# A change to a kernel

A Trainium2 kernel in Tile. Each change is traced through the code before it is run; then its result is given, and at the end why.

## The inputs

From the reference program:

~~~python
D_MODEL = 1024
BATCH = 1
SEQ = 512
DEPTH = 2
DA_HEADS = 4
DA_QK_DIM = 64
DA_V_DIM = 2 * DA_QK_DIM
DA_ROT_DIM = DA_QK_DIM // 4
ROPE_THETA = 500000.0
Q_BLOCK = 128
RET_HEADS = 4
RET_QK_DIM = 32
RET_V_DIM = 2 * RET_QK_DIM
RET_THETA = 10000.0
RET_CHUNK = 128
POOL_GROUPS = 4
POOL_DIM = 64
POOL_WINDOWS = (2, 4, 8, 16)
DA_WIDTH = DA_HEADS * DA_V_DIM
RET_WIDTH = RET_HEADS * RET_V_DIM
POOL_WIDTH = POOL_GROUPS * POOL_DIM
MIX_WIDTH = DA_WIDTH + RET_WIDTH + POOL_WIDTH
SPLIT_SIZES = (DA_HEADS * 2 * DA_QK_DIM, DA_HEADS * 2 * DA_QK_DIM, DA_WIDTH,
               RET_HEADS * RET_QK_DIM, RET_HEADS * RET_QK_DIM, RET_WIDTH, RET_WIDTH,
               POOL_WIDTH)
IN_WIDTH = 2560
D_FF = 2816
CONV_WIDTH = 3
EPS = 1e-6
HEAD_DIM = 64
N_HEADS_TOTAL = D_MODEL // HEAD_DIM
N_SB_HEADS = N_HEADS_TOTAL // 4
DIL_GROUPS = ((128, 1), (512, 4), (2048, 16))
N_DIL_GROUPS = len(DIL_GROUPS)
HEADS_PER_GROUP = (N_HEADS_TOTAL - N_SB_HEADS) // N_DIL_GROUPS
def setup_inputs(seed=0):
    out = dict(first_inputs(seed))
    for name, value in second_inputs(seed + 1).items():
        if name != "x":
            out[name + "_2"] = value
    return out
def setup_inputs(seed=0):
    import zlib
    import numpy as np
    out = dict(_drawn_inputs(seed))
    spreads = {}
    factors = {'norm_ffn1_2': 4.159, 'norm_mix_2': 3.731, 'norm_ffn2_2': 4.237}
    for name, (base, spread) in spreads.items():
        noise = np.random.default_rng([zlib.crc32(name.encode()), seed]).standard_normal(out[name].shape)
        drawn = base * np.exp(spread * noise) if base else spread * noise
        out[name] = __import__('jax').numpy.asarray(drawn.astype(out[name].dtype))
    for name, factor in factors.items():
        out[name] = (out[name] * factor).astype(out[name].dtype)
    return out
~~~

## The kernel

This version passes the check below. Parts that the changes do not touch are left out, as marked.

~~~python
import math
from contextlib import ExitStack
import ml_dtypes
import numpy as np
import concourse.bass as bass
import concourse.tile as tile
from concourse import mybir
from concourse._compat import with_exitstack
F32 = mybir.dt.float32
F32R = mybir.dt.float32r
BF = mybir.dt.bfloat16
AF = mybir.ActivationFunctionType
OP = mybir.AluOpType
AX = mybir.AxisListType.X
L = 2
D = 1024
T = 512
NT = T // 128
KD = D // 128
# ... lines 20 to 23 left out
CHUNK = 1024
# ... lines 25 to 28 left out
class Stream:
# ... lines 30 to 32 left out
        self.specs, self.raw, self.parts = [], {}, {}
# ... lines 34 to 42 left out
    def split_ahead(self):
        while self.split < len(self.specs) and self.split - self.oldest < self.n_split:
            self.load_ahead()
            t = self.raw.pop(self.split)
            hi = self.split_pool.tile([128, CHUNK], F32R, name="whi")
            lo = self.split_pool.tile([128, CHUNK], F32R, name="wlo")
# ... lines 49 to 58 left out
    def release(self, i):
        self.done.add(i)
        del self.parts[i]
        while self.oldest in self.done:
# ... lines 63 to 65 left out
class Block:
    def __init__(self, tc, ctx, a, out):
        self.tc, self.nc, self.a, self.out = tc, tc.nc, a, out
        pool = lambda name, bufs=1, **kw: ctx.enter_context(tc.tile_pool(name=name, bufs=bufs, **kw))
        self.const = pool("const")
        self.keep = pool("keep")
        self.small = pool("small", 4)
        self.gains = pool("gains", 2)
        self.sq = pool("sq", 1)
        raw, parts = pool("wraw", 3), pool("wparts", 4)
        self.psum = pool("psum", 4, space=bass.MemoryType.PSUM)
        ctx.enter_context(tc.manual_schedule())
        self.st = Stream(self.nc, raw, parts, 3, 4)
        self.bg, self.credit = [], 0.0
        self.pending, self.clock = [], 0.0
        self.dense_tag = "a"
        self.n_half = 4
    def tick(self, ns):
        self.clock += ns
        while self.pending and self.pending[0][0] <= self.clock:
            self.pending.pop(0)[2]()
        self.credit += ns
        while self.bg and self.credit > 0:
            try:
                self.credit -= next(self.bg[0])
            except StopIteration:
# ... lines 92 to 97 stand in the diff
                pass
        self.credit = 0.0
    def bank(self, tag, name):
        return self.psum.tile([128, 512], F32, name=name, tag=tag)
    def flip(self):
        self.dense_tag = "b" if self.dense_tag == "a" else "a"
    def split_to(self, hi, lo, src, copy_from=None):
        self.nc.scalar.activation(hi, src, AF.Copy)
        self.nc.vector.tensor_sub(lo, src, hi.bitcast(F32))
    def rstd(self, out, ss, n):
        w = ss.shape[-1]
        self.nc.gpsimd.tensor_scalar(out, ss, 1.0 / n, EPS, op0=OP.mult, op1=OP.add)
        self.nc.gpsimd.tensor_tensor(out, out, self.mhalf[:, :w], op=OP.pow)
    def load_gain(self, src):
        g = self.gains.tile([128, D], F32, name="gain")
        self.nc.sync.dma_start(g, bass.AP(tensor=src.tensor, offset=src.offset, ap=[[0, 128], [1, D]]))
        return g
    def mm3a(self, ps, w, h, first, last):
        mm = self.nc.tensor.matmul
        mm(ps, w[0], h[0], start=first, stop=False)
        mm(ps, w[0], h[1], start=False, stop=False)
        mm(ps, w[1], h[0], start=False, stop=last)
    def mm3b(self, ps, h, w, first, last):
        mm = self.nc.tensor.matmul
        mm(ps, h[0], w[0], start=first, stop=False)
        mm(ps, h[0], w[1], start=False, stop=False)
        mm(ps, h[1], w[0], start=False, stop=last)
    def square_sum(self, acc, src, scale=1.0):
        s = self.sq.tile([128, 512], BF, name="sqs")
        self.nc.scalar.activation(s, src, AF.Square, scale=scale, accum_out=acc)
# ... lines 128 to 136 left out
    def scaled_rows(self, t, r, gain):
        parts = []
        for n in range(2):
            xn = self.small.tile([128, 512], F32, name="xn", bufs=4)
# ... lines 141 to 144 left out
    def to_h(self, t, parts, tag):
        nc = self.nc
        for n in range(2):
            p = self.psum.tile([128, 4, 128], F32, name="ph", tag=tag)
            for j in range(4):
                nc.tensor.transpose(p[:, j, :], parts[n][:, j * 128:(j + 1) * 128], self.ident)
            hi = self.H[0][:, 4 * n:4 * n + 4, t * 128:(t + 1) * 128]
            lo = self.H[1][:, 4 * n:4 * n + 4, t * 128:(t + 1) * 128]
# ... lines 153 to 162 left out
    def fm(self, evacs, halves=False):
        tag = self.dense_tag
        blocks = []
        n = self.n_half if halves else 0
        if halves and n < len(evacs):
            self.fm(evacs[:n], True)
            return self.fm(evacs[n:])
        groups = [evacs] if halves else [[e] for e in evacs]
        for group in groups:
            got = []
            for e in group:
                if not halves:
                    got.append((self.st.take(), self.bank(tag, "pa"), e))
            if halves:
                for h in range(2):
                    self.flush(2 * h + 1)
                    for j, e in enumerate(group):
                        if h == 0:
                            got.append((self.st.take(), self.bank(tag, "pa"), e))
                        (i, w), ps, _ = got[j]
                        c = slice(h * 256, (h + 1) * 256)
                        self.fm_block(ps, w, c, 256)
                        if h == 1:
                            self.st.release(i)
                            got[j][2](ps)
            else:
                for (i, w), ps, e in got:
                    self.fm_block(ps, w, slice(0, 512), 512)
                    self.st.release(i)
                    e(ps)
# ... lines 193 to 197 left out
    def tm(self, nk, width, rows, evac, tag, tail=0):
        per = CHUNK // width
        n_chunks = nk // per
        head = max(0, n_chunks - tail)
        ps = [self.psum.tile([128, width], F32, name="pb", tag=tag) for _ in range(NT)]
        def one(w, k, t):
            j = k % per
            wk = [x[:, j * width:(j + 1) * width] for x in w]
            self.mm3b(ps[t], rows(k, t), wk, k == 0, k == nk - 1)
            self.tick(MM3 * width / 512)
        for c in range(head):
            i, w = self.st.take()
            for k in range(c * per, (c + 1) * per):
                for t in range(NT):
                    one(w, k, t)
            self.st.release(i)
        if head == n_chunks:
            for t in range(NT):
                evac(t, ps[t])
            return
        got = [self.st.take() for _ in range(head, n_chunks)]
        for t in range(NT):
            for c, (i, w) in enumerate(got):
                for k in range((head + c) * per, (head + c + 1) * per):
                    one(w, k, t)
                if t == NT - 1 and c < 1:
                    self.st.release(i)
            evac(t, ps[t])
        for i, w in got[1:]:
            self.st.release(i)
    def finish(self, nk, rows, gain, scale=None, post=None, final=False):
# ... lines 229 to 231 left out
        first, last = self.dense_tag, ("b" if self.dense_tag == "a" else "a")
# ... lines 233 to 236 left out
        def part0(t, ps):
# ... lines 238 to 244 left out
        def part1(t, ps):
            if post is None:
                x = self.X[:, t, 512:]
                nc.vector.scalar_tensor_tensor(x, ps, scale, x, op0=OP.mult, op1=OP.add)
# ... lines 249 to 253 left out
            def add():
                for n, src in ((0, y0[t]), (1, ps)):
                    x = self.X[:, t, n * 512:(n + 1) * 512]
                    nc.vector.scalar_tensor_tensor(src, src, ys[t][:, 3:4], post[:, n * 512:(n + 1) * 512],
                                                   op0=OP.mult, op1=OP.mult)
                    nc.vector.tensor_add(x, x, src)
                    if n == 0:
                        self.x_ready(t, 0, ss[t])
                normed(t)
            self.later(1600, t, add)
        def normed(t):
            self.x_ready(t, 1, ss[t])
            r = self.x_rstd(ss[t])
            def rows_of_h():
                parts = self.scaled_rows(t, r, gain)
                if final:
                    for n in range(2):
                        nc.sync.dma_start(self.out[0, t * 128:(t + 1) * 128, n * 512:(n + 1) * 512], parts[n])
# ... lines 272 to 278 stand in the diff
        self.dense_tag = last
        self.n_half = 4
        if final:
            self.flush(NT)
    def begin(self, gain):
        nc = self.nc
        self.new_h()
        for t in range(NT):
            nc.sync.dma_start(self.X[:, t], self.a["x"][0, t * 128:(t + 1) * 128])
        rows = {}
        def chain(t):
            ss = self.small.tile([128, 2], F32, name="ss", tag="ss", bufs=8)
            for n in range(2):
                self.x_ready(t, n, ss)
            rows[t] = self.scaled_rows(t, self.x_rstd(ss), gain)
        def turn(t):
            self.to_h(t, rows.pop(t), "b")
# ... lines 296 to 301 left out
    def mlp(self, conv, next_gain, final, post=None):
        nc = self.nc
        hid = (self.phase.tile([128, KF, T], F32R, name="hid_hi"), self.phase.tile([128, KF, T], F32R, name="hid_lo"))
        acts = {}
        def put(f, h):
            nc.scalar.activation(hid[0][:, f], h, AF.Copy)
# ... lines 308 to 318 left out
        def conv_gelu(i, ps):
            f, val = divmod(i, 2)
            cw, cb = conv
            c = self.phase.tile([128, 512], F32, name="cv", tag="act", bufs=3)
            nc.scalar.activation(c, ps, AF.Identity, bias=cb[:, i:i + 1], scale=cw[:, 2, i:i + 1])
            for j, s in ((1, 1), (0, 2)):
                nc.vector.scalar_tensor_tensor(c[:, s:], ps[:, :T - s], cw[:, j, i:i + 1], c[:, s:],
                                               op0=OP.mult, op1=OP.add)
# ... lines 327 to 329 left out
            else:
                g = acts.pop(f)
# ... lines 332 to 334 left out
        self.fm(e[:4], halves=True)
        self.fm(e[4:])
        self.flip()
        rows = lambda k, t: [x[:, k, t * 128:(t + 1) * 128] for x in hid]
        self.finish(KF, rows, next_gain, scale=0.5, post=post, final=final)
    def mlp1(self, l, next_gain, final):
        nc, a = self.nc, self.a
        cw = self.phase.tile([128, 3, 2 * KF], F32, name="cw")
        cb = self.phase.tile([128, 2 * KF], F32, name="cb")
        nc.sync.dma_start(cw, a["conv_w"][l])
        nc.sync.dma_start(cb, a["conv_b"][l])
        post = a["norm_mlp_post"][l]
        self.mlp((cw, cb), next_gain, final, post)
    def ffn(self, l, next_gain, final):
        self.mlp(None, next_gain, final)
    def scratch(self, name):
        return self.phase.tile([128, 512], F32, name=name, tag="scr", bufs=self.n_scr)
    def rope(self, out, ps, mask, cos, sin):
        nc = self.nc
        sh = self.scratch("sh")
        nc.vector.stream_shuffle(sh, ps, mask)
        nc.vector.tensor_mul(out, ps, cos)
        nc.gpsimd.tensor_mul(sh, sh, sin)
        nc.gpsimd.tensor_add(out, out, sh)
    ROPE16 = [i ^ 8 if i < 16 else i for i in range(32)]
    ROPE32 = [i ^ 16 for i in range(32)]
    def fm_parts(self, tag, bufs):
        return [self.phase.tile([128, T], F32R, name=f"{tag}_{s}", tag=tag, bufs=bufs) for s in ("hi", "lo")]
    def load_masks(self):
# ... lines 364 to 370 stand in the diff
            at += width
    def mix1(self, l, next_gain, final):
# ... lines 373 to 443 stand in the diff
        units = [(h, t) for h in range(4) for t in range(NT)]
        e, at, rec, o = {}, {}, {}, {}
        def scores(h, t):
            n = 128 * (t + 1)
            q, k = fm[f"q{h}"], fm[f"k{h}"]
            if t == 0:
                rec[h] = self.small.tile([128, NT, 2], F32, name="rec", bufs=3)
            st = self.small.tile([128, 8], F32, name="st")
            es = []
            for m in range(2):
                p = slice(64 * m, 64 * m + 64)
                ps = self.bank(self.bg_tag, "psc")
                d = ps[:, n - 128:n]
                nc.tensor.matmul(d, self.ident_bf, self.causal_qk, start=True, stop=False, skip_group_check=True)
                nc.tensor.matmul(ps[:, :n], q[p, n - 128:n], k[p, :n], start=False, stop=True, skip_group_check=True)
                nc.vector.reduce_max(st[:, m:m + 1], ps[:, :n], axis=AX, negate=True)
                es.append((ps, self.scratch("e")))
            nc.vector.tensor_scalar(st[:, 2:4], st[:, 0:2], 0.125, None, op0=OP.mult)
            for m in range(2):
                ps, x = es[m]
                nc.scalar.activation(x[:, :n], ps[:, :n], AF.Exp, bias=st[:, 2 + m:3 + m], scale=0.125,
                                     accum_out=st[:, 4 + m:5 + m])
            r = rec[h][:, t]
            nc.vector.reciprocal(r, st[:, 4:6])
            nc.vector.scalar_tensor_tensor(st[:, 6:7], r[:, 1:2], st[:, 4:5], neglam, op0=OP.mult, op1=OP.mult)
            x0, x1 = es[0][1], es[1][1]
            nc.vector.scalar_tensor_tensor(x0[:, :n], x1[:, :n], st[:, 6:7], x0[:, :n], op0=OP.mult, op1=OP.add)
            e[h, t] = x0
        def turn(h, t):
            n = 128 * (t + 1)
            x = e.pop((h, t))
            ps = self.bank(self.bg_tag, "pat")
            for b in range(t + 1):
                nc.tensor.transpose(ps[:, b * 128:(b + 1) * 128], x[:, b * 128:(b + 1) * 128], self.ident)
            y = self.scratch("at")
            nc.scalar.activation(y[:, :n], ps[:, :n], AF.Copy)
            at[h, t] = y
        def values(h, t):
            y = at.pop((h, t))
            if t == 0:
                o[h] = self.psum.tile([128, NT, 128], F32, name="po", tag=self.bg_tag)
            for b in range(t + 1):
                nc.tensor.matmul(o[h][:, t], y[:, b * 128:(b + 1) * 128], v[:, b, h * 128:(h + 1) * 128],
                                 start=b == 0, stop=b == t)
        def norm(h):
            x = self.scratch("on").rearrange("p (t d) -> p t d", t=NT)
            nc.vector.tensor_mul(x, o.pop(h), rec[h][:, :, 0:1].to_broadcast([128, NT, 128]))
            s = self.scratch("osq").rearrange("p (t d) -> p t d", t=NT)
            nc.gpsimd.tensor_mul(s, x, x)
            ms = self.small.tile([128, 2, NT], F32, name="oms")
            nc.vector.reduce_sum(ms[:, 0], s, axis=AX)
            self.rstd(ms[:, 1], ms[:, 0], 128)
            nc.gpsimd.tensor_mul(x, x, ms[:, 1, :, None].to_broadcast([128, NT, 128]))
            return x
        def store(h, x):
# ... lines 499 to 504 stand in the diff
            if i < len(units):
                scores(*units[i])
                yield 1500
            if 1 <= i <= len(units):
                turn(*units[i - 1])
                yield 1500
            if 2 <= i <= len(units) + 1:
                h, t = units[i - 2]
                values(h, t)
                if t == NT - 1:
                    normed[h] = norm(h)
                yield 1500
            if i >= 4:
                h, t = units[i - 4]
                if t == NT - 1:
                    store(h, normed.pop(h))
                    yield 1000
    def split_scaled(self, dst, ps, col):
# ... lines 523 to 561 stand in the diff
            x = self.scratch("rc").rearrange("p (g d) -> p g d", g=8)
            nc.vector.tensor_add(x, ps, st[:, 1, :, None].to_broadcast([128, 8, 64]))
            s = self.scratch("rsq").rearrange("p (g d) -> p g d", g=8)
# ... lines 565 to 586 stand in the diff
                g = 2 * c + s
                p = slice(64 * s, 64 * s + 64)
                for b in range(NT):
                    src = u[:, b, g * 64:(g + 1) * 64]
                    nc.tensor.matmul(ps[p, b * 128:(b + 1) * 128], src, band[:, int(b > 0), g],
                                     start=b == 0, stop=True, skip_group_check=True)
                for b in range(NT - 1):
# ... lines 594 to 618 stand in the diff
        self.neg_tri, self.neg_ones = tri[:, 0], tri[:, 1]
        rope = ph.tile([128, 2, T], F32, name="rope")
        load(rope, a["c_rope16"])
        nc.scalar.preload_act_table_set("natural_log_exp_and_others")
        v = ph.tile([128, NT, 6, 3, 64], F32, name="v")
        nc.gpsimd.memset(v[:, :, :, 1], 1.0)
        v_sb = ph.tile([128, NT, 256], F32, name="v_sb")
        fm = {}
        new_fm = lambda name: ph.tile([128, T], F32, name="fm" + name, tag="fm", bufs=17)
        def dil(name):
            def evac(ps):
                fm[name] = new_fm(name)
                self.rope(fm[name], ps, self.ROPE16, rope[:, 0], rope[:, 1])
            return evac
        def plain(name, scale):
            def evac(ps):
                fm[name] = new_fm(name)
                nc.scalar.activation(fm[name], ps, AF.Copy, scale=scale)
            return evac
        def v_rows(g):
            def rows(k, t):
                return [self.tokens(x[:, k], g, t) for x in self.H]
            return rows
        def to_v(g):
            def evac(t, ps):
                nc.scalar.activation(v[:, t, 2 * g:2 * g + 2, 0::2], ps.rearrange("p (a b d) -> p a b d", a=2, b=2), AF.Copy)
            return evac
        def to_vsb(t, ps):
            nc.scalar.activation(v_sb[:, t], ps, AF.Copy)
        o_dil = (ph.tile([128, 2, T], F32R, name="od_hi"), ph.tile([128, 2, T], F32R, name="od_lo"))
# ... lines 649 to 655 left out
        self.fm([dil(n) for n in ("q1", "q3", "q5", "k1", "k3", "k5")])
# ... lines 657 to 661 left out
        self.drain()
# ... lines 663 to 683 left out
        rows = lambda k, t: [x[:, t * 128:(t + 1) * 128] for x in y[k]]
        self.finish(KD, rows, next_gain, scale=1.0, final=final)
# ... lines 686 to 688 left out
    def dilated(self, half, fm, v, o_dil):
        nc = self.nc
        done = {}
        for s in range(2):
# ... lines 693 to 697 left out
            mm = lambda out, lhsT, rhs, first: nc.tensor.matmul(out, lhsT, rhs, start=first, stop=True,
                                                                skip_group_check=True)
            rows = [q[0][:, n * 128:(n + 1) * 128] for n in range(4)]
# ... lines 701 to 750 left out
                    ps = self.psum.tile([128, 4, 128], F32, name="pst", tag=self.bg_tag)
# ... lines 752 to 760 left out
            first = True
            queue = []
            for i in range(len(tiles) + 1):
# ... lines 764 to 766 left out
                if i >= 1:
                    for x, t, g, cols in queue.pop(0):
# ... lines 769 to 771 left out
                        first = False
# ... lines 773 to 777 left out
            lo, hi = slice(0, 64), slice(64, 128)
# ... lines 779 to 785 left out
    def stick(self, fm, v, o_sb):
        nc = self.nc
        mm = lambda out, lhsT, rhs, first: nc.tensor.matmul(out, lhsT, rhs, start=first, stop=True,
                                                            skip_group_check=True)
        for h in range(4):
# ... lines 791 to 813 left out
            for b in range(NT):
                n = T - 128 * b
                x = self.scratch("sw")
                nc.scalar.activation(x[:, :n], z[b], AF.Exp)
                w.append(x[:, :n])
            yield 5000
            if s == 0:
                po = self.bank(self.bg_tag, "pos")
            for b in range(NT):
                mm(po[p, b * 128:], v[:, b, h * 64:(h + 1) * 64], w[b], b == 0)
            if s == 1:
                self.split_to(o_sb[0][:, c], o_sb[1][:, c], po)
            yield 1000
GAIN = {"mix1": "norm_mix_pre", "mlp1": "norm_mlp_pre", "ffn1": "norm_ffn1_2", "mix2": "norm_mix_2", "ffn2": "norm_ffn2_2"}
@with_exitstack
def body(ctx, tc, a, out, stages):
    nc = tc.nc
    B = Block(tc, ctx, a, out)
    for kind, l in stages:
        B.st.specs += [a["w_" + kind][l, i] for i in range(N_CHUNKS[kind])]
    B.ident = B.const.tile([128, 128], F32, name="ident")
    nc.sync.dma_start(B.ident, a["c_ident"])
    B.mhalf = B.const.tile([128, 8], F32, name="mhalf")
    nc.vector.memset(B.mhalf, -0.5)
    B.X = B.const.tile([128, NT, D], F32, name="X")
    gains = [a[GAIN[kind]][l] for kind, l in stages] + [a["norm_final_2"]]
    B.begin(B.load_gain(gains[0]))
    for i, (kind, l) in enumerate(stages):
        with tc.tile_pool(name=f"ph{i}", bufs=1) as B.phase:
# ... lines 843 to 849 stand in the diff
    c["c_ident"] = np.eye(128, dtype=np.float32)
    q, k = i[:, None], i[None, :]
    masked = lambda ok: np.where(ok, 0.0, NEG)
    causal = masked(k <= q)
    resid = masked((k <= q) & (k % 4 == q % 4))
# ... lines 855 to 861 stand in the diff
        half = rot // 2
        inv = np.float32(theta) ** (-np.arange(0, rot, 2, dtype=np.float32) / np.float32(rot))
        ang = (np.arange(T, dtype=np.float32)[None, :] * inv.astype(np.float32)[:, None]).astype(np.float32)
        cos, sin = np.cos(ang.astype(np.float64)), np.sin(ang.astype(np.float64))
        tab = np.zeros((128, 2, T))
        tab[:, 0] = 1.0
        for p in range(128):
            d = p % head
            if d < rot:
                tab[p, 0] = cos[d % half]
# ... lines 872 to 882 stand in the diff
        for first in range(2):
            for t in range(128):
                n = min(t + 1, w) if first == 0 else w
                band[max(0, t - w + 1):t + 1, first, g, t] = 1.0 / n
                band[t, first, g, t] -= 1.0
        for t in range(w - 1):
            prev[128 + t - w + 1:, g, t] = 1.0 / w
    c["c_band"], c["c_bprev"] = band.astype(np.float32), prev.astype(np.float32)
    return c
def tiles_a(w):
    n = w.shape[2] // 128
    return w.reshape(L, KD, 128, n, 128).transpose(0, 3, 2, 1, 4).reshape(L, n, 128, CHUNK)
def tiles_b(w, width):
    per = CHUNK // width
    k, n = w.shape[1] // (128 * per), w.shape[2] // width
    return w.reshape(L, k, per, 128, n, width).transpose(0, 4, 1, 3, 2, 5).reshape(L, n * k, 128, CHUNK)
def arrange(inp):
    a = {}
    for name in ("x", "norm_mix_pre", "norm_mix_post", "lambda_q1", "lambda_k1", "lambda_q2", "lambda_k2",
# ... lines 902 to 915 stand in the diff
    a["w_mlp1"] = np.concatenate([pairs(up[:, :, :FF], up[:, :, FF:]), tiles_b(inp["w_down"], 512)], axis=1)
    for n in ("1", "2"):
        a["w_ffn" + n] = np.concatenate([pairs(inp[f"ffn{n}_w_gate_2"], inp[f"ffn{n}_w_up_2"]),
                                         tiles_b(inp[f"ffn{n}_w_down_2"], 512)], axis=1)
    w = inp["w_in_2"]
    fa, order = tiles_a(w), []
    take = lambda n: order.append(fa[:, n:n + 1])
    for n in (0, 2, 4, 6, 8, 10):
        take(n)
    order += [tiles_b(w[:, :, 1536 + 256 * g:1792 + 256 * g], 256) for g in range(3)]
    for n in (1, 3, 5, 7, 9, 11, 18, 19, 20, 21):
        take(n)
    order.append(tiles_b(w[:, :, 2816:3072], 256))
    for n in range(24, 40):
        take(n)
    both = np.stack([inp["w_proj_dil_2"], inp["w_proj_sb_2"]], axis=1).reshape(L, 2, 2, 128, 4, 2, 128)
    order.append(both.transpose(0, 4, 3, 5, 1, 2, 6).reshape(L, 4, 128, CHUNK))
    a["w_mix2"] = np.concatenate(order + [tiles_b(inp["w_out_2"], 512)], axis=1)
    cw = inp["conv_w"].reshape(L, 3, 2, KF, 128).transpose(0, 4, 1, 3, 2)
    a["conv_w"] = np.ascontiguousarray(cw).reshape(L, 128, 3, 2 * KF)
    cb = inp["conv_b"].reshape(L, 2, KF, 128).transpose(0, 3, 2, 1)
    a["conv_b"] = np.ascontiguousarray(cb).reshape(L, 128, 2 * KF)
    cols = np.zeros((L, 128, 8), np.float32)
    cols[:, :, 0] = inp["diff_subln"]
# ... lines 940 to 946 stand in the diff
    import concourse.bacc as bacc
    from concourse.bass_utils import run_bass_kernel_spmd
    arrays = arrange({k: np.asarray(v) for k, v in inputs.items()})
    nc = bacc.Bacc("TRN2", target_bir_lowering=False, num_devices=1)
    a = {name: nc.dram_tensor(name, x.shape, mybir.dt.from_np(x.dtype), kind="ExternalInput").ap()
         for name, x in arrays.items()}
    out = nc.dram_tensor("out", (1, T, D), F32, kind="ExternalOutput").ap()
    with tile.TileContext(nc) as tc:
# ... lines 955 to 957 left out
~~~

## The check

Each version is built for the chip and then run in the instruction-level simulator with its race detector on. The run must end, and the outputs must be finite and agree with the reference within bounds. A version can fail by a data race, a semaphore race, a deadlock, NaN or inf, wrong values, a read of memory that it has not written, or a refusal by the build. The simulator fills memory that was never written with NaN and refuses most reads of bytes that still belong to an earlier tile. Tile gives a tile its slot at its first write; tiles of one tag take their slots in the order in which the code first writes them, while other ready work may be reordered; a deadlock over slots is found when the kernel is built.

## Change 1, to the kernel above

~~~diff
--- before.py
+++ after.py
@@ -92,6 +92,12 @@
                 self.bg.pop(0)
         if not self.bg:
             self.credit = min(self.credit, 0.0)
+    def until(self, ready):
+        while not ready():
+            try:
+                next(self.bg[0])
+            except StopIteration:
+                self.bg.pop(0)
     def drain(self):
         while self.bg:
             for _ in self.bg.pop(0):
@@ -272,7 +278,7 @@
                 else:
                     self.later(1800 if t < NT - 1 else math.inf, t, lambda: self.to_h(t, parts, first))
             self.later(2300 if post is None else 4300, t, rows_of_h)
-        self.tm(nk, 512, rows, part0, first, tail=2)
+        self.tm(nk, 512, rows, part0, first)
         if not final:
             self.new_h()
         self.tm(nk, 512, rows, part1, last, tail=3 if post is None else 4)
@@ -364,7 +370,7 @@
         self.bg_tag = "b" if self.dense_tag == "a" else "a"
         w = sum(n for _, n in BF_CONSTS)
         t = self.phase.tile([128, w], BF, name="masks")
-        self.nc.sync.dma_start(t, self.a["c_bf"])
+        self.nc.gpsimd.dma_start(t, self.a["c_bf"])
         at = 0
         for name, width in BF_CONSTS:
             setattr(self, name, t[:, at:at + width])
@@ -373,71 +379,71 @@
         nc, a, ph = self.nc, self.a, self.phase
         self.n_scr = 10
         lam_init = 0.8 - 0.6 * math.exp(-0.3 * l)
-        load = nc.sync.dma_start
+        load = nc.gpsimd.dma_start
+        rope_q = ph.tile([128, 2, T], F32, name="rope_q")
+        load(rope_q, a["c_rope_rq"])
+        rope_k = ph.tile([128, 2, T], F32, name="rope_k")
+        load(rope_k, a["c_rope_rk"])
+        rope_da = ph.tile([128, 2, T], F32, name="rope_da")
+        load(rope_da, a["c_rope16"])
         self.load_masks()
-        rope_da = ph.tile([128, 2, T], F32, name="rope_da", tag="rope")
-        load(rope_da, a["c_rope16"])
         lams = ph.tile([128, 4, 64], F32, name="lams")
         for j, name in enumerate(("lambda_q1", "lambda_k1", "lambda_q2", "lambda_k2")):
             s = a[name][l]
             load(lams[:, j], bass.AP(tensor=s.tensor, offset=s.offset, ap=[[0, 128], [1, 64]]))
         cols = ph.tile([128, 8], F32, name="cols")
         load(cols, a["mix_cols"][l])
-        pw = ph.tile([128, 2, 64], F32, name="pw")
-        load(pw, a["pool_w"][l])
+        pw = ph.tile([128, 2, 128], F32, name="pw")
+        nc.gpsimd.memset(pw, 0.0)
+        for s in range(2):
+            p = slice(64 * s, 64 * s + 64)
+            load(pw[p, :, p], a["pool_w"][l, p])
         band = ph.tile([128, 2, 4, 128], F32, name="band")
         load(band, a["c_band"])
         bprev = ph.tile([128, 4, 16], F32, name="bprev")
         load(bprev, a["c_bprev"])
-        decay = ph.tile([128, 4, T], F32, name="decay")
-        load(decay, a["c_decay"])
         post = a["norm_mix_post"][l]
         lam = ph.tile([128, 8], F32, name="lam")
-        nc.vector.tensor_mul(lams[:, 0], lams[:, 0], lams[:, 1])
-        nc.vector.tensor_mul(lams[:, 2], lams[:, 2], lams[:, 3])
-        nc.vector.reduce_sum(lam[:, 0:1], lams[:, 0], axis=AX)
-        nc.vector.reduce_sum(lam[:, 1:2], lams[:, 2], axis=AX)
-        nc.scalar.activation(lam[:, 2:4], lam[:, 0:2], AF.Exp)
-        nc.vector.tensor_sub(lam[:, 4:5], lam[:, 3:4], lam[:, 2:3])
-        nc.vector.tensor_scalar(lam[:, 5:6], lam[:, 4:5], -lam_init, None, op0=OP.add)
         neglam = lam[:, 5:6]
-        nc.vector.tensor_scalar(cols[:, 0:1], cols[:, 0:1], 1.0 - lam_init, None, op0=OP.mult)
+        def lambdas():
+            nc.vector.tensor_mul(lams[:, 0], lams[:, 0], lams[:, 1])
+            nc.vector.tensor_mul(lams[:, 2], lams[:, 2], lams[:, 3])
+            nc.vector.reduce_sum(lam[:, 0:1], lams[:, 0], axis=AX)
+            nc.vector.reduce_sum(lam[:, 1:2], lams[:, 2], axis=AX)
+            nc.scalar.activation(lam[:, 2:4], lam[:, 0:2], AF.Exp)
+            nc.vector.tensor_sub(lam[:, 4:5], lam[:, 3:4], lam[:, 2:3])
+            nc.vector.tensor_scalar(lam[:, 5:6], lam[:, 4:5], -lam_init, None, op0=OP.add)
+            nc.vector.tensor_scalar(cols[:, 0:1], cols[:, 0:1], 1.0 - lam_init, None, op0=OP.mult)
         fm = {}
-        mix_da = [self.fm_parts("mda", 8) for _ in range(4)]
-        v_da = ph.tile([128, NT, 512], F32, name="v_da", tag="v_da")
+        mix = {}
+        v_da = ph.tile([128, NT, 512], F32, name="v_da")
         vg = ph.tile([128, NT, 512], F32, name="vg")
         u = ph.tile([128, NT, 256], F32, name="u")
         def to_fm(name, mask, tab):
             def evac(ps):
-                fm[name] = ph.tile([128, T], F32, name="fm" + name, tag="fm", bufs=10)
-                self.rope(fm[name], ps, mask, tab()[:, 0], tab()[:, 1])
+                fm[name] = ph.tile([128, T], F32, name="fm" + name, tag="fm", bufs=8)
+                self.rope(fm[name], ps, mask, tab[:, 0], tab[:, 1])
             return evac
         def to_tm(dst):
             def evac(t, ps):
                 nc.scalar.activation(dst[:, t], ps, AF.Copy)
             return evac
         h_rows = lambda k, t: [x[:, k, t * 128:(t + 1) * 128] for x in self.H]
-        da = lambda n: to_fm(n, self.ROPE16, lambda: rope_da)
-        self.fm([da("q0"), da("k0"), da("q1"), da("k1")], halves=True)
-        self.tm(KD, 512, h_rows, to_tm(v_da), self.dense_tag)
-        fm_order = (("q2", "k2"), ("q3", "k3"))
-        self.bg.append(self.diff_attention(fm, v_da, neglam, cols[:, 0:1], mix_da))
-        for q, k in fm_order:
-            self.fm([da(q), da(k)])
-        rope_r = ph.tile([128, 2, T], F32, name="rope_r", tag="rope")
-        load(rope_r, a["c_rope32"])
-        ret = lambda n: to_fm(n, self.ROPE32, lambda: rope_r)
-        self.fm([ret("qr"), ret("kr")])
-        self.tm(KD, 512, h_rows, to_tm(vg), self.dense_tag)
-        self.tm(KD, 256, h_rows, to_tm(u), self.dense_tag)
-        self.drain()
-        mix_rp = [self.fm_parts("fm", 10) for _ in range(4)]
-        self.bg.append(self.retention(fm, vg, decay, cols[:, 2:4], mix_rp))
-        self.bg.append(self.pooling(u, band, bprev, pw, cols[:, 4:6], mix_rp))
-        self.drain()
+        da = lambda n: to_fm(n, self.ROPE16, rope_da)
+        dense = self.dense_tag
+        self.fm([to_fm("qr", self.ROPE32, rope_q), to_fm("kr", self.ROPE32, rope_k), da("q0"), da("k0")], halves=True)
+        self.tm(KD, 512, h_rows, to_tm(vg), dense)
+        self.bg.append(self.retention(fm, vg, cols[:, 2:4], mix))
+        self.tm(KD, 256, h_rows, to_tm(u), dense)
+        lambdas()
+        self.bg.append(self.pooling(u, band, bprev, pw, cols[:, 4:6], mix))
+        self.tm(KD, 512, h_rows, to_tm(v_da), dense)
+        self.bg.append(self.diff_attention(fm, v_da, neglam, cols[:, 0:1], mix))
+        self.fm([da(n + str(h)) for h in (1, 2, 3) for n in "qk"])
         def rows(k, t):
-            c = slice(t * 128, (t + 1) * 128)
-            return [x[:, c] for x in (mix_da[k] if k < 4 else mix_rp[k - 4])]
+            k = (k + 4) % KD
+            self.until(lambda: k in mix)
+            return [x[:, t * 128:(t + 1) * 128] for x in mix[k]]
         self.finish(KD, rows, next_gain, post=post, final=final)
     def diff_attention(self, fm, v, neglam, gcol, mix):
         nc = self.nc
@@ -499,6 +505,7 @@
             ps = self.bank(self.bg_tag, "pot")
             for t in range(NT):
                 nc.tensor.transpose(ps[:, t * 128:(t + 1) * 128], x[:, t], self.ident)
+            mix[h] = self.fm_parts("mix", 16)
             self.split_scaled(mix[h], ps, gcol)
         normed = {}
         for i in range(len(units) + 4):
@@ -523,39 +530,50 @@
         nc = self.nc
         nc.scalar.activation(dst[0], ps, AF.Identity, bias=0.0, scale=col)
         nc.vector.scalar_tensor_tensor(dst[1], ps, col, dst[0].bitcast(F32), op0=OP.mult, op1=OP.subtract)
-    def retention(self, fm, vg, decay, gcols, mix):
-        nc = self.nc
+    def retention(self, fm, vg, gcols, mix):
+        nc = self.nc
+        mm = nc.tensor.matmul
+        q, k = fm["qr"], fm["kr"]
         sg = vg[:, :, 256:]
         nc.scalar.activation(sg, sg, AF.Silu)
-        o = [self.psum.tile([128, 2, 4, 64], F32, name=f"pr{j}", tag=self.bg_tag) for j in range(2)]
-        q, k = fm["qr"], fm["kr"]
-        units = [(h, b) for h in range(4) for b in range(NT)]
-        sd, opened = {}, set()
-        def scores(h, b):
+        kt = self.scratch("kt")
+        ps = self.bank(self.bg_tag, "pkt")
+        for b in range(NT):
+            nc.tensor.transpose(ps[:, b * 128:(b + 1) * 128], k[:, b * 128:(b + 1) * 128], self.ident)
+        nc.scalar.activation(kt, ps, AF.Copy)
+        yield 1500
+        sd = []
+        for h in range(4):
             p = slice(32 * h, 32 * h + 32)
-            n = T - 128 * b
-            ps = self.bank(self.bg_tag, "prs")
-            nc.tensor.matmul(ps[:, :n], k[p, b * 128:(b + 1) * 128], q[p, b * 128:], start=True, stop=True)
-            x = self.scratch("sd")
-            nc.vector.tensor_mul(x[:, :n], ps[:, :n], decay[:, h, :n])
-            sd[h, b] = x
-        def values(h, b):
-            x = sd.pop((h, b))
-            for t in range(b, NT):
-                j = t // 2
-                nc.tensor.matmul(o[j][:, t % 2, h], x[:, (t - b) * 128:(t - b + 1) * 128],
-                                 vg[:, b, h * 64:(h + 1) * 64], start=j not in opened, stop=b == t,
-                                 skip_group_check=True)
-                opened.add(j)
-        for i in range(len(units) + 1):
-            if i < len(units):
-                scores(*units[i])
-            if i >= 1:
-                values(*units[i - 1])
-            yield 1000
+            ps = self.psum.tile([128, NT, 128], F32, name="prs", tag=self.bg_tag)
+            for b in range(NT):
+                c = slice(b * 128, (b + 1) * 128)
+                mm(ps[:, b], k[p, c], q[p, c], start=True, stop=True)
+            x = self.scratch("sd").rearrange("p (b t) -> p b t", b=NT)
+            nc.vector.tensor_mul(x, ps, self.keep_kq[:, None, :].to_broadcast([128, NT, 128]))
+            sd.append(x)
+            yield 1500
+        state = self.phase.tile([128, 2, 4, 64], F32, name="state")
+        nc.gpsimd.memset(state, 0.0)
+        pst = self.psum.tile([128, 4, 64], F32, name="pst", tag=self.bg_tag)
         xs = []
         for j in range(2):
-            ps = o[j].rearrange("p t h d -> p (t h) d")
+            o = self.psum.tile([128, 2, 4, 64], F32, name="pr", tag=self.bg_tag)
+            for t in (2 * j, 2 * j + 1):
+                for h in range(4):
+                    mm(o[:, t % 2, h], sd[h][:, t], vg[:, t, h * 64:(h + 1) * 64],
+                       start=t % 2 == 0 and h == 0, stop=t == 0, skip_group_check=True)
+                if t > 0:
+                    mm(o[:, t % 2], q[:, t * 128:(t + 1) * 128], state[:, t % 2], start=False, stop=True,
+                       skip_group_check=True)
+                if t < NT - 1:
+                    mm(pst, kt[:, t * 128:(t + 1) * 128], vg[:, t, :256], start=t == 0, stop=True,
+                       skip_group_check=True)
+                    for h in range(4):
+                        p = slice(32 * h, 32 * h + 32)
+                        nc.vector.tensor_copy(state[p, (t + 1) % 2, h], pst[p, h])
+                yield 2500
+            ps = o.rearrange("p t h d -> p (t h) d")
             st = self.small.tile([128, 4, 8], F32, name="rst", bufs=2)
             nc.vector.reduce_sum(st[:, 0], ps, axis=AX, negate=True)
             nc.vector.tensor_scalar(st[:, 1], st[:, 0], 1.0 / 64, None, op0=OP.mult)
@@ -565,22 +583,25 @@
             nc.gpsimd.tensor_mul(s, x, x)
             nc.vector.reduce_sum(st[:, 2], s, axis=AX)
             self.rstd(st[:, 3], st[:, 2], 64)
-            y = self.scratch("rn")
-            nc.gpsimd.tensor_mul(y.rearrange("p (t c) -> p t c", t=2), x.rearrange("p (t h) d -> p t (h d)", t=2),
+            nc.gpsimd.tensor_mul(s.rearrange("p (t h) d -> p t (h d)", t=2), x.rearrange("p (t h) d -> p t (h d)", t=2),
                                  sg[:, 2 * j:2 * j + 2])
-            y = y.rearrange("p (g d) -> p g d", g=8)
-            nc.vector.tensor_mul(y, y, st[:, 3, :, None].to_broadcast([128, 8, 64]))
+            y = self.scratch("rn").rearrange("p (g d) -> p g d", g=8)
+            nc.gpsimd.tensor_mul(y, s, st[:, 3, :, None].to_broadcast([128, 8, 64]))
             xs.append(y)
-            yield 1000
+            yield 2500
+        yield 5000
         for c in range(2):
             ps = self.bank(self.bg_tag, "prt")
             for t in range(NT):
                 src = xs[t // 2][:, 4 * (t % 2) + 2 * c:4 * (t % 2) + 2 * c + 2]
                 nc.tensor.transpose(ps[:, t * 128:(t + 1) * 128], src.rearrange("p h d -> p (h d)"), self.ident)
-            self.split_scaled(mix[c], ps, gcols[:, c:c + 1])
+            parts = self.fm_parts("mix", 16)
+            self.split_scaled(parts, ps, gcols[:, c:c + 1])
+            mix[4 + c] = parts
             yield 1000
     def pooling(self, u, band, bprev, pw, gcols, mix):
         nc = self.nc
+        pooled = []
         for c in range(2):
             ps = self.bank(self.bg_tag, "ppl")
             for s in range(2):
@@ -594,25 +615,21 @@
                     src = u[:, b, g * 64:(g + 1) * 64]
                     nc.tensor.matmul(ps[p, (b + 1) * 128:(b + 1) * 128 + 16], src, bprev[:, g],
                                      start=False, stop=True, skip_group_check=True)
+                yield 2000
             x = self.scratch("pl")
             nc.scalar.activation(x, ps, AF.Copy)
-            yield 1500
-            py = self.bank(self.bg_tag, "ppy")
-            py2 = self.bank(self.bg_tag, "ppy")
-            for s, q in ((0, py), (1, py2)):
-                p = slice(64 * s, 64 * s + 64)
-                nc.tensor.matmul(q[p], pw[p, c], x[p], start=True, stop=True)
-            for s, q in ((0, py), (1, py2)):
-                p = slice(64 * s, 64 * s + 64)
-                hi, lo = [x[p] for x in mix[2 + c]]
-                nc.scalar.activation(hi, q[p], AF.Identity, bias=0.0, scale=gcols[p, c:c + 1])
-                nc.vector.scalar_tensor_tensor(lo, q[p], gcols[p, c:c + 1], hi.bitcast(F32),
-                                               op0=OP.mult, op1=OP.subtract)
-            yield 1500
+            pooled.append(x)
+        for c in range(2):
+            ps = self.bank(self.bg_tag, "ppy")
+            nc.tensor.matmul(ps, pw[:, c], pooled[c], start=True, stop=True)
+            parts = self.fm_parts("mix", 16)
+            self.split_scaled(parts, ps, gcols[:, c:c + 1])
+            mix[6 + c] = parts
+            yield 2000
     def mix2(self, l, next_gain, final):
         nc, a, ph = self.nc, self.a, self.phase
         self.n_scr = 8
-        load = nc.sync.dma_start
+        load = nc.gpsimd.dma_start
         self.load_masks()
         tri = ph.tile([128, 2, 128], F32, name="tri")
         load(tri, a["c_tri"])
@@ -843,7 +860,7 @@
             f = B.ffn if kind in ("ffn1", "ffn2") else getattr(B, kind)
             f(l, gains[i + 1], i == len(stages) - 1)
 BF_CONSTS = [("ident_bf", 128), ("causal_qk", 128), ("resid_qk", 128), ("window_qk", 256),
-             ("causal_kq", 128), ("resid_kq", 128), ("window_kq", 256), ("strict_kq", 128)]
+             ("causal_kq", 128), ("resid_kq", 128), ("window_kq", 256), ("strict_kq", 128), ("keep_kq", 128)]
 def constants():
     c = {}
     i = np.arange(128)
@@ -855,7 +872,8 @@
     window = np.concatenate([masked(k >= q), causal], axis=1)
     window_t = np.concatenate([causal.T, masked(k >= q).T], axis=1)
     strict_t = masked(k < q).T
-    c["c_bf"] = np.concatenate([np.eye(128), causal, resid, window, causal.T, resid.T, window_t, strict_t],
+    c["c_bf"] = np.concatenate([np.eye(128), causal, resid, window, causal.T, resid.T, window_t, strict_t,
+                                 (k <= q).T],
                                axis=1).astype(ml_dtypes.bfloat16)
     c["c_tri"] = np.stack([-(q >= k).astype(np.float32), -np.ones((128, 128), np.float32)], axis=1)
     def rope(head, rot, theta):
@@ -872,11 +890,11 @@
                 tab[p, 1] = -sin[d % half] if d < half else sin[d % half]
         return tab.astype(np.float32)
     c["c_rope16"] = rope(64, 16, 500000.0)
-    c["c_rope32"] = rope(32, 32, 10000.0)
-    log_g = np.log(1.0 - 2.0 ** (-5.0 - np.arange(4)))
-    diff = np.arange(T)[None, :] - i[:, None]
-    dec = np.where(diff >= 0, np.exp(np.maximum(diff, 0) * log_g[:, None, None]), 0.0) * 32 ** -0.5
-    c["c_decay"] = np.ascontiguousarray(dec.transpose(1, 0, 2)).astype(np.float32)
+    r = rope(32, 32, 10000.0).astype(np.float64)
+    gamma = (1.0 - 2.0 ** (-5.0 - np.arange(4)))[i // 32, None, None]
+    t = np.arange(T)[None, None, :]
+    c["c_rope_rq"] = (r * gamma ** t).astype(np.float32)
+    c["c_rope_rk"] = (r * gamma ** -t.astype(np.float64) * 32 ** -0.5).astype(np.float32)
     band = np.zeros((128, 2, 4, 128))
     prev = np.zeros((128, 4, 16))
     for g, w in enumerate((2, 4, 8, 16)):
@@ -902,14 +920,12 @@
                  "norm_mlp_pre", "norm_mlp_post", "norm_ffn1_2", "norm_mix_2", "norm_ffn2_2", "norm_final_2"):
         a[name] = np.ascontiguousarray(inp[name])
     w = inp["w_in"]
-    fa, order = tiles_a(w), []
-    for h in (0, 1):
+    fa = tiles_a(w)
+    order = [fa[:, 12:14], fa[:, 0:1], fa[:, 4:5], tiles_b(w[:, :, 1792:2304], 512), tiles_b(w[:, :, 2304:], 256),
+             tiles_b(w[:, :, 1024:1536], 512)]
+    for h in (1, 2, 3):
         order += [fa[:, h:h + 1], fa[:, 4 + h:5 + h]]
-    order.append(tiles_b(w[:, :, 1024:1536], 512))
-    for h in (2, 3):
-        order += [fa[:, h:h + 1], fa[:, 4 + h:5 + h]]
-    order += [fa[:, 12:14], tiles_b(w[:, :, 1792:2304], 512), tiles_b(w[:, :, 2304:], 256)]
-    a["w_mix1"] = np.concatenate(order + [tiles_b(inp["w_out"], 512)], axis=1)
+    a["w_mix1"] = np.concatenate(order + [tiles_b(np.roll(inp["w_out"], -512, axis=1), 512)], axis=1)
     def pairs(g, u):
         return np.stack([tiles_a(g), tiles_a(u)], axis=2).reshape(L, 2 * KF, 128, CHUNK)
     up = inp["w_up"]
@@ -940,7 +956,8 @@
     cols[:, :, 2:4] = inp["ret_norm"].reshape(L, 2, 128).transpose(0, 2, 1)
     cols[:, :, 4:6] = inp["pool_scale"].reshape(L, 2, 128).transpose(0, 2, 1)
     a["mix_cols"] = cols
-    a["pool_w"] = np.ascontiguousarray(inp["pool_w"].reshape(L, 2, 2, 64, 64).transpose(0, 2, 3, 1, 4)).reshape(L, 128, 2, 64)
+    pw = inp["pool_w"].reshape(L, 2, 2, 64, 64).transpose(0, 2, 3, 1, 4)
+    a["pool_w"] = np.ascontiguousarray(pw).reshape(L, 128, 2, 64)
     a.update(constants())
     return a
 def kernel(**inputs):
~~~

### Trace

1. The diff, in order.
 - `until` steps `self.bg[0]` until a condition holds.
 - `finish`: the first `tm` loses `tail=2`.
 - `load_masks`, `mix1` and `mix2` move loads from the sync queue to gpsimd.
 - `mix1`: three rope tables get slots of their own. `decay` goes. `pw` becomes [128, 2, 128]. Tag "fm" goes from 10 to 8 slots, and tag "mda" (8 slots) is replaced by tag "mix" (16). Projections are reordered, and `rows` rotates k by 4.
 - `diff_attention.store` makes `mix[h]` late.
 - `retention` becomes chunked, with `kt`, `state` and `pst`.
 - `pooling` uses one block-diagonal matmul per c.
 - Constants: `keep_kq` and the gamma-scaled ropes are added. The order of `w_mix1` and the layout of `pool_w` change.

2. `until` and the removed `drain`. Could `finish` open tag `last` banks while background work still takes them? `first` is the dense tag; background work uses the other. In the first `tm`, k = 0 asks for mix[4], k = 3 for mix[7], k = 4 for mix[0] and k = 7 for mix[3]. mix[3] is set in the final `store`, whose step runs through `split_scaled` to `yield 1000`. Only the generator's end is left, and it takes no bank. The second `tm` starts after that, so this closes.

3. Weight order. The `fm` call takes qr, kr, q0, k0. The host order is `fa[:, 12:14]`, `fa[:, 0:1]`, `fa[:, 4:5]`. Next come vg (1792:2304), u (2304:), v_da (1024:1536), then q1,k1,q2,k2,q3,k3. `n + str(h)` for h outer and n inner gives the same list. `np.roll(..., -512, axis=1)` puts row block 4 first, and `(k + 4) % KD` maps k = 0 to 4 and k = 7 to 3. These agree.

4. Pooling operands. `pw` is zeroed by a gpsimd memset, then `load(pw[p, :, p], ...)` writes a [64, 2, 64] block on each half; Tile orders these overlapping writes. The matmul contracts 128 partitions, with zeros off the diagonal blocks. `ps` is [128, 512], one bank. No byte is unwritten.

5. Retention decay. Rows p = 32h carry gamma by `i // 32`. q is scaled by gamma^t and k by gamma^-s, so the product gives gamma^(t-s). For the smallest gamma, 0.96875, gamma^-511 is about 1.1e7, finite in fp32. `keep_kq` is `(k <= q).T`, laid out [key, query] as `ps[:, b]` is. Finite and right.

6. Retention PSUM bits. For j = 0, t = 0, h = 0 has start and clears the bank of `o`; h = 1..3 and all of t = 1 meet clear bits and overwrite. At t = 1, `mm(o[:, 1], q, state[:, 1])` meets set bits and adds. For j = 1, t = 2 does the same in a new `o`, then adds state[:, 0]; t = 3 adds state[:, 1]. `pst` starts at t = 0 and adds at t = 1 and 2, with copies between. The Trainium skill's PSUM page says a clear `has_written` bit overwrites, a set one accumulates, and synchronised mid-group reads are permitted. The state off-diagonals stay zero from the memset. One point stays unsettled: `pst` is [128, 4, 64] against a moving operand [128, 256]. The counts agree at 256; whether the builder demands equal ranks is not shown.

7. Slots of "fm". qr, kr and four q/k pairs make 10 tiles in 8 slots. The last two, q3 and k3, take the slots of qr and kr. Retention's last use of q is at t = 3, and its generator heads the queue. Would k3's write wait on retention matmuls placed later in the PE stream? Retention yields about 1500 + 6000 + 5000 ns before q's last read. The u projection, the v_da projection and four `fm` blocks tick far more (each `fm` block is 24 matmuls of 512 columns). This closes.

8. Space in `mix1`, since growth is large. Phase bytes per partition before:
 - mda 8 × 2048 = 16384; fm 10 × 2048 = 20480; rope 4096; pw 512; decay 8192; masks 1280 × 2 = 2560. Sum 52224.
 - unchanged: lams 1024, cols and lam 64, v_da 8192, vg 8192, u 4096, band 4096, bprev 256, scr 10 × 2048 = 20480. Sum 46400.
 - old phase: 98624.
 After:
 - mix 16 × 2048 = 32768; fm 8 × 2048 = 16384; ropes 3 × 4096 = 12288; pw 1024; state 2048; masks 1408 × 2 = 2816. Sum 67328.
 - with 46400: 113728, a growth of 15104.

9. What persists beside the phase:
 - X 4 × 1024 × 4 = 16384; ident 512; mhalf 32.
 - H hi and lo, each indexed over 8 × 512 four-byte elements: 32768.
 - gains 2 × 4096 = 8192; sqs 1024.
 - wparts, `whi` and `wlo` at 4 × 4096 each: 32768.
 - wraw 3 × 4096 = 12288 if raw is fp32 (its line is left out).
 - xn 4 × 2048 = 8192.
 Sum 112160. The Trainium skill's SBUF page gives 224 KiB active less 16 KiB of descriptor scratch, about 208 KiB = 212992.
 Old total: 98624 + 112160 = 210784, leaving 2208 for the small statistics, consistent with a build that passes. New total: 113728 + 112160 = 225888, over by 12896.

10. Could a hidden line rescue that? Dropping wraw altogether still gives 213600, 608 above the limit, before the small tiles. No diff line shrinks `n_scr` (still 10), wparts, gains or xn. Could late first writes share slots? "mix" and "fm" are separate tags with fixed slot counts in the same open pool, so each reserves its bytes. As a cross-check, the MLP phase holds hid 2 × 45056, act 6144, cw and cb 704: 96960 + 112160 = 209120, which fits. So the sum matches phases that build and rejects only the new one.

11. Forecast. Schedule, bits, weight order and values close in steps 2 to 7. The space need of `mix1` exceeds the partition on every schedule and would be met while the kernel is built, ahead of anything at run time. The remaining doubt is the exact limit and the unprinted allocations. A refusal for lack of SBUF space is expected.

Verdict before the run: the build refuses it (chance of passing: 14 in 100).

### Result

The version was refused by the build.

~~~text
ValueError: Not enough space for pool "ph0" with 111.0625 kb per partition, max_allocated=0 in MemoryType.SB. There was 97.21875 kb per partition left
  Pool allocated at kernel.py:859
  line 972, in kernel: body(tc, a, out, STAGES)
~~~

## Trying a fix

Steps 8 to 10 found this fault. Their 113728 bytes for `mix1` are the message's 111.0625 kb for "ph0"; 97.21875 kb is 99552 bytes. The repair must free 14176 bytes: seven 2048-byte pieces, six rope halves and `state`, can share the slots of "mix".

~~~diff
--- before.py
+++ after.py
@@ -381,10 +381,12 @@
         lam_init = 0.8 - 0.6 * math.exp(-0.3 * l)
         load = nc.gpsimd.dma_start
-        rope_q = ph.tile([128, 2, T], F32, name="rope_q")
-        load(rope_q, a["c_rope_rq"])
-        rope_k = ph.tile([128, 2, T], F32, name="rope_k")
-        load(rope_k, a["c_rope_rk"])
-        rope_da = ph.tile([128, 2, T], F32, name="rope_da")
-        load(rope_da, a["c_rope16"])
+        def table(name, src):
+            tab = [ph.tile([128, T], F32, name=name + s, tag="mix", bufs=16) for s in ("_cos", "_sin")]
+            for j in range(2):
+                load(tab[j], src[:, j])
+            return tab
+        rope_q = table("rope_q", a["c_rope_rq"])
+        rope_k = table("rope_k", a["c_rope_rk"])
+        rope_da = table("rope_da", a["c_rope16"])
         self.load_masks()
         lams = ph.tile([128, 4, 64], F32, name="lams")
@@ -423,5 +425,5 @@
             def evac(ps):
                 fm[name] = ph.tile([128, T], F32, name="fm" + name, tag="fm", bufs=8)
-                self.rope(fm[name], ps, mask, tab[:, 0], tab[:, 1])
+                self.rope(fm[name], ps, mask, tab[0], tab[1])
             return evac
         def to_tm(dst):
@@ -554,5 +556,5 @@
             sd.append(x)
             yield 1500
-        state = self.phase.tile([128, 2, 4, 64], F32, name="state")
+        state = self.phase.tile([128, 2, 4, 64], F32, name="state", tag="mix", bufs=16)
         nc.gpsimd.memset(state, 0.0)
         pst = self.psum.tile([128, 4, 64], F32, name="pst", tag=self.bg_tag)
~~~

The phase falls by 14336 to 99392 bytes, 160 below the limit. Tag "mix" now has 23 tiles in 16 slots. The seven late ones are the lo part of `mix[0]` and the pairs of heads 1 to 3; they take the slots of the rope halves and of `state`. Head 2's lo part and head 3 need `rope_da` and `state` finished, and both are by then. Remaining risks are faults the refusal hid: the rank of `pst`, slots of "fm", and values. Chance of passing: 77 in 100.

The patched version passed the check.

The patch cures the shortage; the check passed, though the patched version was not run on a chip. The run bears out the space total and the 23 tiles in 16 slots, but does not show which slot each late tile took. It gives up separate slots for the rope tables and `state`, so seven late parts of `mix` must wait for those uses.

## Why change 1 failed

The case turns on one rule: where no tile is placed with `offset=`, every tag of an open pool holds slots of its own for the whole phase, so the pool's sum must fit in what the other open pools leave, whatever the order of execution. The refusal shows the rule, and the Trainium skill's SBUF page gives a usable size that agrees with it. Before the change `mix1` needed 98624 bytes and fitted with 928 to spare.

On a chip. The build refuses this version, so no program exists and nothing reaches a chip.

The trace in hindsight. The forecast was right, and step 8 decided it. Steps 9 and 10 put the excess at 12896; by the message it is 14176. Step 9 set the small tiles aside, and they can account for most of the 1280 between them, but the message does not itemise it.

Step 7 is false in "1500 + 6000 + 5000 ns before q's last read": the yields before it are 1500, 6000, three of 2500 for j = 0 and one of 2500 for t = 2, in all 17500. Its closing also rests on the unprinted value of `MM3`. The patched version keeps "fm" at 8 slots and passes, so its conclusion holds there.

Step 1 is false in "the layout of `pool_w`" change: the host expression is only split over two lines and gives the same array. What changes is the tile `pw` and the loads into it. This does not touch the verdict.

The doubt in step 6 about `pst` is settled too: the patched version keeps that matmul, and the build accepts it.

Step 9 took H and the raw weight tiles from left-out lines. The result settles what the limit and the unprinted allocations together leave, not each of them.

To carry over. When a change adds or enlarges tiles, turns tiles that shared a tag into tiles of their own, or raises a tag's slot count, add up the phase pool in bytes before and after, and compare the new sum with what the other open pools leave.
